# Hybrid layer: two SwiGLU FFNs around attention and causal convolution

A Trainium2 kernel in Tile, and a series of changes to it. Each change is traced through the code, then its result is given.

The kernel runs one layer over 256 tokens in two blocks of 128: a SwiGLU FFN, a mixer of sliding-window attention with sinks beside a 31-tap causal convolution, and a second FFN, each followed by a residual LayerNorm. `Steps` streams the weights through four `raw` buffers and splits each into high and low F32R parts in a ring of six, and `mm3` or its FFN form adds three products on the tensor engine into PSUM. Each `st.step()` issues the work deferred by `st.at` that has come due, up to two more splits, and the background convolution taps. `tokens_by` accumulates 512-column chunks in psB tiles and `evacuate` adds each into the SBUF residual `xt`; in its tail block 0 finishes first, so that its norm overlaps the matmuls of block 1. Tile places all semaphores and gives slots at first write, while `tc.manual_schedule(engines=ENGINES)` names all five engines.

## The inputs

The reference program's inputs, by name, type and shape:

~~~text
x: float32 [1, 256, 2048]
ffn1_w_gate: float32 [1, 2048, 5632]
ffn1_w_up: float32 [1, 2048, 5632]
ffn1_w_down: float32 [1, 5632, 2048]
ln1_g: float32 [1, 2048]
ln1_b: float32 [1, 2048]
w_in: float32 [1, 2048, 3328]
b_in: float32 [1, 3328]
attn_sinks: float32 [1, 16]
conv_dw_w: float32 [1, 31, 1024]
conv_dw_b: float32 [1, 1024]
conv_ln_g: float32 [1, 1024]
conv_ln_b: float32 [1, 1024]
w_out: float32 [1, 2048, 2048]
b_out: float32 [1, 2048]
ln2_g: float32 [1, 2048]
ln2_b: float32 [1, 2048]
ffn2_w_gate: float32 [1, 2048, 5632]
ffn2_w_up: float32 [1, 2048, 5632]
ffn2_w_down: float32 [1, 5632, 2048]
ln3_g: float32 [1, 2048]
ln3_b: float32 [1, 2048]
~~~

## The kernel

This version passes the check below.

~~~python
import math
from contextlib import ExitStack
import concourse.bass as bass
import concourse.tile as tile
from concourse import mybir
from concourse._compat import with_exitstack
from concourse.masks import make_identity
F32 = mybir.dt.float32
F32R = mybir.dt.float32r
BF16 = mybir.dt.bfloat16
I32 = mybir.dt.int32
AF = mybir.ActivationFunctionType
ALU = mybir.AluOpType
AX = mybir.AxisListType
PSUM = bass.MemoryType.PSUM
P = 128
D = 2048
S = 256
DFF = 5632
KT = D // P
JT = DFF // P
JA = 24
JT0 = 2
NC_ = D // 512
HD = 64
NT = 8
CK = 31
ALPHA = 2.0 ** 0.25
SCALE = 1.0 / math.sqrt(HD)
EPS = 1e-5
NEG = -1e30
RSQRT_SEED = float(0x5F3759DF)
RAW_BUFS = 4
RING = 6
LEAD = 4
SKEW = 6
BC = 6
ORDER = "ccqqccqqccqqcc"
TAPS = 6
HB = 5
POOL_FIRST = 3
POOL_FROM, POOL_TO, POOL_EACH = 12, 60, 2
ZB = 5
LN_AT = ((5, 0, 0), (5, 0, 1), (6, 1, 0), (6, 2, 0), (6, 1, 1), (6, 3, 0), (6, 0, 2), (6, 2, 1), (7, 3, 1), (7, 0, 2), (7, 0, 2), (8, 0, 2))
ATT = (1, 1, 2, 2, 3, 4, 5)
ENGINES = {getattr(mybir.EngineType, e) for e in ("PE", "DVE", "Activation", "Pool", "SP")}
class Steps:
    def __init__(self, nc, pool, items, pooled):
        self.nc, self.pool, self.items, self.pooled = nc, pool, items, pooled
        self.loaded = self.open = 0
        self.jobs, self.made, self.done = [], 0, 0
        self.ready, self.used, self.now = {}, 0, 0
        self.later, self.background = [], None
        self.count = 0
    def load(self):
        while self.open < RAW_BUFS and self.loaded < len(self.items):
            kind, src, dst = self.items[self.loaded]
            i = self.loaded
            self.loaded += 1
            self.open += 1
            raw = self.pool.tile([P, 2, 1024], F32, tag="raw", name=f"raw{i}", bufs=RAW_BUFS)
            if kind == "x":
                part = raw.rearrange("p a b -> p (a b)")[:, : src.shape[1] * S].rearrange("p (k n) -> p k n", n=S)
                pieces = 2 if i == 0 else 1
                n = src.shape[1] // pieces
                for a in range(pieces):
                    k = slice(a * n, (a + 1) * n)
                    self.nc.sync.dma_start(part[:, k], src[:, k])
                    self.jobs.append((None, part[:, k], dst[:, k], a == pieces - 1))
            else:
                src = src.rearrange("p (h n) -> p h n", h=2)
                if i < 4:
                    for h in range(2):
                        self.nc.sync.dma_start(raw[:, h], src[:, h])
                else:
                    self.nc.sync.dma_start(raw, src)
                for h in range(2):
                    self.jobs.append((self.count, raw[:, h], None, h == 1))
                    self.count += 1
    def split(self):
        nc = self.nc
        n, raw, dst, last = self.jobs.pop(0)
        if n is None:
            nc.scalar.copy(dst[:, :, 0, :], raw)
            nc.vector.tensor_tensor(out=dst[:, :, 1, :], in0=raw, in1=dst[:, :, 0, :].bitcast(F32), op=ALU.subtract)
        else:
            hi = self.pool.tile([P, 1024], F32R, tag="hi", name=f"hi{n}", bufs=RING)
            lo = self.pool.tile([P, 1024], F32R, tag="lo", name=f"lo{n}", bufs=RING)
            nc.scalar.copy(hi, raw)
            eng = nc.gpsimd if n in self.pooled else nc.vector
            eng.tensor_tensor(out=lo, in0=raw, in1=hi.bitcast(F32), op=ALU.subtract)
            self.ready[n] = (hi, lo)
            self.made = n + 1
        if last:
            self.open -= 1
            self.load()
    def ahead(self, most):
        while most > 0 and self.jobs:
            n = self.jobs[0][0]
            if n is not None and n >= min(self.used + LEAD, self.done + RING):
                break
            self.split()
            most -= 1
    def take(self):
        n = self.used
        self.used += 1
        while n not in self.ready:
            self.split()
        return self.ready.pop(n)
    def release(self):
        self.done += 1
    def at(self, delay, work, after=False):
        self.later.append((self.now + delay, after, work))
    def step(self):
        self.now += 1
        for after in (False, True):
            due = [x for x in self.later if x[0] <= self.now and x[1] == after]
            self.later = [x for x in self.later if not (x[0] <= self.now and x[1] == after)]
            for x in due:
                x[2]()
            if not after:
                self.ahead(2)
        if self.background is not None:
            self.background()
@with_exitstack
def hybrid_layer(
    ctx: ExitStack, tc: tile.TileContext, xT, x, wt1, wu1, wd1, win, wout, wt2, wu2, wd2,
    rows, ln_cols, b_in, b_tok, sinks, cw, cpar, out,
):
    nc = tc.nc
    const = ctx.enter_context(tc.tile_pool(name="const", bufs=1))
    wpool = ctx.enter_context(tc.tile_pool(name="wpool", bufs=1))
    act = ctx.enter_context(tc.tile_pool(name="act", bufs=1))
    small = ctx.enter_context(tc.tile_pool(name="small", bufs=4))
    psA = ctx.enter_context(tc.tile_pool(name="psA", bufs=2, space=PSUM))
    psB = ctx.enter_context(tc.tile_pool(name="psB", bufs=3, space=PSUM))
    psC = ctx.enter_context(tc.tile_pool(name="psC", bufs=1, space=PSUM))
    xcat = act.tile([P, KT, 2, S], F32R, tag="xcat", name="xcat0")
    items = []
    def add(*srcs):
        items.extend(("w", s, None) for s in srcs)
    def add_ffn(wt, wu, wd):
        for q in range(4):
            if wt is wt1:
                k = slice(4 * q, 4 * q + 4)
                items.append(("x", xT[:, k, :], xcat[:, k]))
            add(wt[q])
        for j0, j1 in ((0, JA), (JA, JT)):
            for j in range(max(j0, JT0), j1):
                add(wu[j, 0], wu[j, 1])
            for c in range(NC_):
                add(*(wd[c, g] for g in range(j0 // 4, j1 // 4)))
    add_ffn(wt1, wu1, wd1)
    first = 2 * (len(items) - 4)
    add(*(win[i] for i in range(26)))
    for half in (0, 1):
        for c in range(NC_):
            add(*(wout[c, 2 * half + g] for g in range(2)))
    second = 2 * (len(items) - 4)
    add_ffn(wt2, wu2, wd2)
    pooled = set(range(first + POOL_FROM, first + POOL_TO, POOL_EACH))
    for n in (first, second):
        pooled |= set(range(n, n + POOL_FIRST))
    st = Steps(nc, wpool, items, pooled)
    st.load()
    ident = const.tile([P, P], F32, name="ident")
    make_identity(nc, ident)
    ident_b = const.tile([P, P], BF16, name="ident_b")
    nc.gpsimd.tensor_copy(ident_b, ident)
    mask = const.tile([P, 3 * P], BF16, name="mask")
    nc.gpsimd.memset(mask, 0.0)
    for lo_, base, mult, step in ((0, 0, 1, -1), (P, -1, -1, 1), (2 * P, 0, 1, -1)):
        nc.gpsimd.affine_select(
            out=mask[:, lo_ : lo_ + P], in_=mask[:, lo_ : lo_ + P], compare_op=ALU.is_ge,
            fill=NEG, base=base, pattern=[[step, P]], channel_multiplier=mult,
        )
    bias = const.tile([P, 26], F32, name="bias")
    cw_sb = const.tile([P, NT, CK], F32, name="cw_sb")
    cp_sb = const.tile([P, 3, NT], F32, name="cp_sb")
    psink = const.tile([P, NT, 2, 2], F32, name="psink")
    nsink = const.tile([P, NT, 2, 2], F32, name="nsink")
    xt = act.tile([P, 2, D], F32, name="xt")
    def load_constants():
        nc.sync.dma_start(bias, b_in)
        nc.sync.dma_start(cw_sb, cw)
        nc.sync.dma_start(cp_sb, cpar)
        nc.sync.dma_start(
            psink, sinks.rearrange("t b h -> (t b h)").partition_broadcast(P).rearrange("p (t b h) -> p t b h", t=NT, b=2)
        )
        nc.gpsimd.tensor_scalar(out=nsink, in0=psink, scalar1=-1.0, scalar2=None, op0=ALU.mult)
    def load_tokens(b):
        nc.sync.dma_start(xt[:, b], x[b * P : (b + 1) * P, :])
        st.at(4, lambda: nc.scalar.mul(xt[:, b], xt[:, b], ALPHA))
    def row_chunk(r, c, name):
        t = act.tile([P, 512], F32, tag="bc", name=name, bufs=BC)
        nc.sync.dma_start(t, rows[r, c * 512 : (c + 1) * 512].partition_broadcast(P))
        return t
    def evacuate(ps, b, c, factor, stats):
        y = xt[:, b, c * 512 : (c + 1) * 512]
        nc.vector.scalar_tensor_tensor(out=y, in0=ps, scalar=factor, in1=y, op0=ALU.mult, op1=ALU.add)
        if stats is not None:
            nc.vector.bn_stats(out=stats[b][:, c, :], in_=y)
    def new_stats(name):
        return [small.tile([P, NC_, 6], F32, tag=f"st{b}", name=f"{name}{b}", bufs=1) for b in range(2)]
    def rsqrt(var, y, between=()):
        v = small.tile([P, 1], F32, tag="rs_v", name="rs_v")
        w = small.tile([P, 1], F32, tag="rs_w", name="rs_w")
        t = small.tile([P, 1], F32, tag="rs_t", name="rs_t")
        nc.vector.tensor_scalar(out=v, in0=var, scalar1=EPS, scalar2=None, op0=ALU.add)
        nc.vector.tensor_scalar(
            out=y.bitcast(I32), in0=v.bitcast(I32), scalar1=-0.5, scalar2=RSQRT_SEED,
            op0=ALU.mult, op1=ALU.add,
        )
        nc.vector.tensor_scalar(out=w, in0=v, scalar1=-0.5, scalar2=None, op0=ALU.mult)
        for _ in range(3):
            if between:
                between.pop(0)()
            nc.vector.tensor_scalar(out=t, in0=y, scalar1=y, scalar2=w, op0=ALU.mult, op1=ALU.mult)
            nc.vector.tensor_scalar(out=y, in0=t, scalar1=1.5, scalar2=y, op0=ALU.add, op1=ALU.mult)
    waiting = []
    def norm_to_features(b, stats, par, gcol, xc):
        mv, r = par[:, b, 0:2], par[:, b, 2:3]
        zs, tps = [], []
        def turn(c):
            if c % 2 == 0:
                tps.append(psA.tile([P, 2, 4, P], F32, tag="gu", name=f"tp{b}_{c}"))
            tp = tps[c // 2][:, c % 2]
            for k in range(4):
                nc.tensor.transpose(tp[:, k], zs[c][:, k * P : (k + 1) * P], ident)
        def scale(c):
            tp = tps[c // 2][:, c % 2]
            k4, cols = slice(4 * c, 4 * c + 4), slice(b * P, (b + 1) * P)
            full = zs[c].rearrange("p (k n) -> p k n", k=4)
            for k in range(4):
                g, be = (lnp[:, gcol + n, 4 * c + k : 4 * c + k + 1] for n in range(2))
                nc.scalar.activation(full[:, k], tp[:, k], AF.Identity, scale=g, bias=be)
            nc.scalar.copy(xc[:, k4, 0, cols], full)
            waiting.append(lambda: nc.vector.tensor_tensor(
                out=xc[:, k4, 1, cols], in0=full, in1=xc[:, k4, 0, cols].bitcast(F32), op=ALU.subtract
            ))
        def settle(most=9):
            for _ in range(min(most, len(waiting))):
                waiting.pop(0)()
        nc.vector.bn_aggr(out=mv, in_=stats[b].rearrange("p c s -> p (c s)"))
        rsqrt(mv[:, 1:2], r, waiting)
        settle()
        for c in range(NC_):
            z = act.tile([P, 512], F32, tag="z", name=f"z{b}_{c}", bufs=ZB)
            nc.vector.tensor_scalar(
                out=z, in0=xt[:, b, c * 512 : (c + 1) * 512], scalar1=mv[:, 0:1], scalar2=r,
                op0=ALU.subtract, op1=ALU.mult,
            )
            zs.append(z)
        for n, c, what in LN_AT:
            st.at(n, lambda c=c, what=what: (turn(c) if what == 0 else scale(c) if what == 1 else settle(1)))
    def residuals(par, row, more, eng, start, every):
        def scale():
            for b in range(2):
                nc.vector.tensor_scalar(
                    out=par[:, b, 3:4], in0=par[:, b, 2:3], scalar1=ALPHA, scalar2=None, op0=ALU.mult
                )
        st.at(start, scale)
        for c in range(NC_):
            at = start + 1 + c * every
            def get(c=c, at=at):
                g, be = row_chunk(row, c, f"rg{row}_{c}"), row_chunk(row + 1, c, f"rb{row}_{c}")
                bo = row_chunk(more, c, f"ro{row}_{c}") if more is not None else None
                ys = [xt[:, b, c * 512 : (c + 1) * 512] for b in range(2)]
                work = [lambda: nc.scalar.mul(be, be, ALPHA)]
                if more is not None:
                    work.append(lambda: eng.tensor_tensor(out=be, in0=be, in1=bo, op=ALU.add))
                for b in range(2):
                    work.append(lambda b=b: nc.vector.tensor_scalar(
                        out=ys[b], in0=ys[b], scalar1=par[:, b, 0:1], scalar2=par[:, b, 3:4],
                        op0=ALU.subtract, op1=ALU.mult,
                    ))
                    work.append(lambda b=b: eng.tensor_tensor(out=ys[b], in0=ys[b], in1=g, op=ALU.mult))
                    work.append(lambda b=b: eng.tensor_tensor(out=ys[b], in0=ys[b], in1=be, op=ALU.add))
                for n, x_ in enumerate(work):
                    st.at(2 + n, x_, True)
            st.at(at, get, True)
    def norm_to_rows(b, stats, par, gb, store):
        mv, r = par[:, b, 0:2], par[:, b, 2:3]
        nc.vector.bn_aggr(out=mv, in_=stats[b].rearrange("p c s -> p (c s)"))
        def scaled(c):
            y = xt[:, b, c * 512 : (c + 1) * 512]
            nc.vector.scalar_tensor_tensor(
                out=y, in0=y, scalar=mv[:, 0:1], in1=gb[c][0], op0=ALU.subtract, op1=ALU.mult
            )
        scaled(0)
        rsqrt(mv[:, 1:2], r, [lambda c=c: scaled(c) for c in range(1, NC_)])
        for c in range(NC_):
            y = xt[:, b, c * 512 : (c + 1) * 512]
            nc.vector.scalar_tensor_tensor(out=y, in0=y, scalar=r, in1=gb[c][1], op0=ALU.mult, op1=ALU.add)
            store(b, c, y)
    def mm3(ps, s_hi, s_lo, m_hi, m_lo, start, stop):
        nc.tensor.matmul(ps, s_hi, m_hi, start=start, stop=False)
        nc.tensor.matmul(ps, s_hi, m_lo, start=False, stop=False)
        nc.tensor.matmul(ps, s_lo, m_hi, start=False, stop=stop)
    def token_mm(ps, lhs, k0, t, nk, b, w):
        for q in range(2):
            k = 2 * t + q
            at = (slice(None), k0 + k, slice(b * P, (b + 1) * P))
            n = slice(q * 512, (q + 1) * 512)
            mm3(ps, lhs[0][at], lhs[1][at], w[0][:, n], w[1][:, n], k == 0, k == nk - 1)
    def token_group(xc, skew):
        lhs = (xc[:, :, 0, :], xc[:, :, 1, :])
        ps = [psB.tile([P, 512], F32, tag="acc", name=f"grp{b}") for b in range(2)]
        held = []
        for t in range(skew):
            held.append(st.take())
            token_mm(ps[0], lhs, 0, t, KT, 0, held[t])
            st.step()
        for t in range(skew):
            token_mm(ps[1], lhs, 0, t, KT, 1, held[t])
            st.release()
            st.step()
        for t in range(skew, KT // 2):
            w = st.take()
            for b in range(2):
                token_mm(ps[b], lhs, 0, t, KT, b, w)
            st.release()
            st.step()
        return ps
    def tokens_by(lhs, k0, nk, factor, stats, finish):
        half = nk // 2
        order = [(c, t) for c in range(NC_) for t in range(half)]
        skew = SKEW if finish is not None else 0
        held, sums = [], {}
        for n, (c, t) in enumerate(order):
            if t == 0:
                sums[c] = [psB.tile([P, 512], F32, tag="acc", name=f"acc{b}") for b in range(2)]
            w = st.take()
            token_mm(sums[c][0], lhs, k0, t, nk, 0, w)
            if t == half - 1:
                evacuate(sums[c][0], 0, c, factor, stats)
            if n >= len(order) - skew:
                held.append((c, t, w))
            else:
                token_mm(sums[c][1], lhs, k0, t, nk, 1, w)
                st.release()
            if t == half - 1 and not held:
                evacuate(sums[c][1], 1, c, factor, stats)
            if n == len(order) - 1 and skew:
                finish(0)
            st.step()
        for n, (c, t, w) in enumerate(held):
            token_mm(sums[c][1], lhs, k0, t, nk, 1, w)
            st.release()
            if t == half - 1:
                evacuate(sums[c][1], 1, c, factor, stats)
            if n == skew - 1:
                finish(1)
            st.step()
    def ffn(xc, tag, skew, begun, prepare, finish):
        with tc.tile_pool(name=f"ffn{tag}", bufs=2) as pool:
            for part, (j0, j1) in enumerate(((0, JA), (JA, JT))):
                n = j1 - j0
                hh = pool.tile([P, JA, S], F32R, tag="hh", name=f"hh{part}", bufs=1)
                hl = pool.tile([P, JA, S], F32R, tag="hl", name=f"hl{part}", bufs=1)
                if part == 0:
                    ps = token_group(xc, skew)
                    tp = psA.tile([P, 2, 512], F32, tag="gu", name="tph")
                    hts = []
                    def swiglu(ps=ps, hts=hts, pool=pool):
                        for b in range(2):
                            sl = pool.tile([P, S], F32, tag="sl", name="slt")
                            nc.scalar.activation(sl, ps[b][:, :S], AF.Silu)
                            ht = pool.tile([P, S], F32, tag="hf", name="ht")
                            nc.vector.tensor_tensor(out=ht, in0=sl, in1=ps[b][:, S:], op=ALU.mult)
                            hts.append(ht)
                    def turn(tp=tp, hts=hts, hh=hh, hl=hl):
                        for b in range(2):
                            for i in range(JT0):
                                nc.tensor.transpose(
                                    tp[:, i, b * P : (b + 1) * P], hts[b][:, i * P : (i + 1) * P], ident
                                )
                        nc.scalar.copy(hh[:, :JT0], tp[:, :, :S])
                        nc.vector.tensor_tensor(
                            out=hl[:, :JT0], in0=tp[:, :, :S], in1=hh[:, :JT0].bitcast(F32), op=ALU.subtract
                        )
                    swiglu()
                    st.at(2, turn)
                    begun()
                for j in range(JT0 if part == 0 else 0, n):
                    gu = psA.tile([P, 2, 512], F32, tag="gu", name="gu")
                    for m in range(2):
                        for h in range(2):
                            hi, lo = st.take()
                            for q in range(8):
                                k = 8 * h + q
                                w = slice(q * P, (q + 1) * P)
                                nc.tensor.matmul(
                                    gu[:, m, :], hi[:, w], xc[:, k].rearrange("p a n -> p (a n)"),
                                    start=k == 0, stop=False,
                                )
                                nc.tensor.matmul(
                                    gu[:, m, S:], lo[:, w], xc[:, k, 0, :], start=False, stop=k == KT - 1,
                                )
                            st.release()
                            if (m, h) != (1, 1):
                                st.step()
                    corr = pool.tile([P, 2, S], F32, tag="corr", name="corr")
                    both = pool.tile([P, 2, S], F32, tag="both", name="both")
                    sl = pool.tile([P, S], F32, tag="sl", name="sl")
                    hf = pool.tile([P, S], F32, tag="hf", name="hf")
                    def gate(gu=gu, corr=corr, both=both, sl=sl):
                        nc.scalar.copy(corr, gu[:, :, S:])
                        nc.vector.tensor_tensor(out=both, in0=gu[:, :, :S], in1=corr, op=ALU.add)
                    def swish(both=both, sl=sl, hf=hf):
                        nc.scalar.activation(sl, both[:, 0], AF.Silu)
                        nc.vector.tensor_tensor(out=hf, in0=sl, in1=both[:, 1], op=ALU.mult)
                    def split(j=j, hf=hf, hh=hh, hl=hl):
                        nc.scalar.copy(hh[:, j], hf)
                        nc.vector.tensor_tensor(
                            out=hl[:, j], in0=hf, in1=hh[:, j].bitcast(F32), op=ALU.subtract
                        )
                    gate()
                    st.at(1, swish, True)
                    st.at(2, split, True)
                    st.step()
                if part == 1:
                    prepare(pool)
                stats = new_stats(f"st{tag}") if part == 1 else None
                tokens_by((hh, hl), 0, n, 0.5, stats, (lambda b: finish(b, stats)) if part == 1 else None)
    def params(name):
        return small.tile([P, 2, 4], F32, tag=name, name=name, bufs=1)
    lnp = const.tile([P, 4, KT], F32, name="lnp")
    def begun1():
        load_constants()
        nc.sync.dma_start(lnp, ln_cols)
        for b in range(2):
            st.at(8 + 4 * b, lambda b=b: load_tokens(b))
    x1 = act.tile([P, KT, 2, S], F32R, tag="xcat", name="xcat1")
    par1, par2, par3 = params("par1"), params("par2"), params("par3")
    ffn(xcat, "1", 0, begun1, lambda pool: None, lambda b, s: norm_to_features(b, s, par1, 0, x1))
    x2 = mixer(tc, nc, locals())
    rows3 = []
    def prepare3(pool):
        for c in range(NC_):
            g = pool.tile([P, 512], F32, tag=("corr", "both")[c % 2], name=f"g3{c}")
            nc.sync.dma_start(g, rows[5, c * 512 : (c + 1) * 512].partition_broadcast(P))
            rows3.append((g, row_chunk(6, c, f"b3{c}")))
    def store(b, c, y):
        nc.sync.dma_start(out[b * P : (b + 1) * P, c * 512 : (c + 1) * 512], y)
    ffn(
        x2, "2", SKEW, lambda: residuals(par2, 3, None, nc.vector, 4, 4), prepare3,
        lambda b, s: norm_to_rows(b, s, par3, rows3, store),
    )
def mixer(tc, nc, env):
    act, small, psA, psB, st = env["act"], env["small"], env["psA"], env["psB"], env["st"]
    xt, x1, mm3, tokens_by = env["xt"], env["x1"], env["mm3"], env["tokens_by"]
    bias, cw_sb, cp_sb, nsink, psink = (env[k] for k in ("bias", "cw_sb", "cp_sb", "nsink", "psink"))
    ident, ident_b, mask = env["ident"], env["ident_b"], env["mask"]
    blk = [slice(b * P, (b + 1) * P) for b in range(2)]
    with tc.tile_pool(name="mix", bufs=1) as pool:
        mh = pool.tile([P, 2 * NT, S], F32R, name="mh")
        ml = pool.tile([P, 2 * NT, S], F32R, name="ml")
        cv = pool.tile([P, NT, S], F32, name="cv")
        bk = act.tile([P, 512], F32, tag="bc", name="bk", bufs=BC)
        nc.sync.dma_start(bk, env["b_tok"].partition_broadcast(P))
        grp = env["token_group"](x1, SKEW)
        kvq = pool.tile([P, 2, 512], F32, name="kvq")
        kT = pool.tile([P, S], F32, name="kT")
        qTs = {t: pool.tile([P, S], F32, tag="qT", name="qT", bufs=3) for t in range(2)}
        v = [kvq[:, b, P : 2 * P] for b in range(2)]
        for b in range(2):
            nc.vector.tensor_tensor(out=kvq[:, b], in0=grp[b], in1=bk, op=ALU.add)
        def turn_first():
            tq = psA.tile([P, 2, 512], F32, tag="gu", name="tq")
            for b in range(2):
                for n, col in enumerate((0, 2, 3)):
                    nc.tensor.transpose(
                        tq[:, n // 2, (n % 2) * S + b * P : (n % 2) * S + (b + 1) * P],
                        kvq[:, b, col * P : (col + 1) * P], ident,
                    )
            nc.scalar.copy(kT, tq[:, 0, :S])
            nc.scalar.copy(qTs[0], tq[:, 0, S:])
            nc.scalar.copy(qTs[1], tq[:, 1, :S])
            attend(0)
            st.at(3, lambda: attend(1))
        st.at(1, turn_first)
        env["residuals"](env["par1"], 0, 2, nc.gpsimd, 3, 8)
        def features(ps):
            for half in range(2):
                w = st.take()
                for q in range(8):
                    k = 8 * half + q
                    n = slice(q * P, (q + 1) * P)
                    mm3(ps, w[0][:, n], w[1][:, n], x1[:, k, 0, :], x1[:, k, 1, :], k == 0, k == KT - 1)
                st.release()
                if half == 0:
                    st.step()
        hcs = [pool.tile([P, CK - 1 + S], F32, name=f"hc{i}") for i in range(HB)]
        for hc in hcs:
            nc.gpsimd.memset(hc[:, : CK - 1], 0.0)
        chains, todo = [], []
        def taps(n=TAPS):
            while n > 0:
                if not chains:
                    if len(todo) < 2:
                        return
                    for u in range(2):
                        i, hc = todo.pop(0)
                        acc = cv[:, i] if u else env["psC"].tile([P, S], F32, tag="conv", name="conv")
                        chains.append([lambda k=k, i=i, hc=hc, acc=acc: tap(k, i, hc, acc) for k in range(CK)])
                for chain in chains[:]:
                    chain.pop(0)()
                    n -= 1
                    if not chain:
                        chains.remove(chain)
        def tap(k, i, hc, acc):
            if k == 0:
                nc.scalar.activation(
                    acc, hc[:, :S], AF.Identity, scale=cw_sb[:, i, 0:1], bias=cp_sb[:, 0, i : i + 1]
                )
            else:
                nc.vector.scalar_tensor_tensor(
                    out=acc if k < CK - 1 else cv[:, i], in0=hc[:, k : k + S], scalar=cw_sb[:, i, k : k + 1],
                    in1=acc, op0=ALU.mult, op1=ALU.add,
                )
        def glu(i, ps):
            hc = hcs[i % HB]
            sg = pool.tile([P, S], F32, tag="sg", name="sg", bufs=2)
            nc.scalar.activation(sg, ps[:, S:], AF.Sigmoid, bias=bias[:, 18 + i : 19 + i])
            nc.vector.scalar_tensor_tensor(
                out=hc[:, CK - 1 :], in0=ps[:, :S], scalar=bias[:, 10 + i : 11 + i], in1=sg,
                op0=ALU.add, op1=ALU.mult,
            )
            todo.append((i, hc))
        spans = [slice(0, P), slice(P, 3 * P)]
        def attend(i):
            qT = qTs.pop(i)
            sc = psA.tile([P, 2, 512], F32, tag="gu", name="sc")
            for h in range(2):
                r = slice(h * HD, (h + 1) * HD)
                nc.tensor.matmul(sc[:, h, : 3 * P], ident_b, mask, start=True, stop=False)
                nc.tensor.matmul(sc[:, h, :P], qT[r, :P], kT[r, :P], start=False, stop=False)
                nc.tensor.matmul(sc[:, h, P : 3 * P], qT[r, P:], kT[r, :], start=False, stop=True)
            mx = small.tile([P, 2, 2], F32, tag="mx", name="mx")
            nm = small.tile([P, 2, 2], F32, tag="nm", name="nm")
            se = small.tile([P, 2, 2], F32, tag="se", name="se")
            sm = small.tile([P, 2, 2], F32, tag="sm", name="sm")
            pr = pool.tile([P, 2, 3 * P], F32, tag="pr", name="pr", bufs=2)
            pT = pool.tile([P, 2, 3 * P], F32, tag="pT", name="pT", bufs=2)
            tps = []
            def most():
                for b in range(2):
                    nc.vector.tensor_reduce(out=mx[:, b], in_=sc[:, :, spans[b]], axis=AX.X, op=ALU.max)
                nc.vector.scalar_tensor_tensor(
                    out=nm, in0=mx, scalar=-SCALE, in1=nsink[:, i], op0=ALU.mult, op1=ALU.min
                )
                nc.vector.tensor_tensor(out=se, in0=psink[:, i], in1=nm, op=ALU.add)
            def exps():
                for h in range(2):
                    for b in range(2):
                        nc.scalar.activation(
                            pr[:, h, spans[b]], sc[:, h, spans[b]], AF.Exp, bias=nm[:, b, h : h + 1], scale=SCALE,
                            accum_out=sm[:, b, h : h + 1],
                        )
                nc.scalar.activation(se, se, AF.Exp)
            def shares():
                nc.vector.tensor_tensor(out=sm, in0=sm, in1=se, op=ALU.add)
                nc.vector.reciprocal(sm, sm)
            def divide():
                for h in range(2):
                    for b in range(2):
                        nc.scalar.mul(pr[:, h, spans[b]], pr[:, h, spans[b]], sm[:, b, h : h + 1])
            def turn():
                tp = psA.tile([P, 2, 512], F32, tag="gu", name="tp")
                for h in range(2):
                    for n in range(3):
                        nc.tensor.transpose(
                            tp[:, h, n * P : (n + 1) * P], pr[:, h, n * P : (n + 1) * P], ident
                        )
                nc.scalar.copy(pT, tp[:, :, : 3 * P])
                tps.append(tp)
            def values():
                o = tps[0][:, :, 3 * P :]
                for h in range(2):
                    r = slice(h * HD, (h + 1) * HD)
                    nc.tensor.matmul(o[r, 0], v[0][:, r], pT[:, h, :P], start=True, stop=True)
                    nc.tensor.matmul(o[r, 1], v[0][:, r], pT[:, h, P : 2 * P], start=True, stop=False)
                    nc.tensor.matmul(o[r, 1], v[1][:, r], pT[:, h, 2 * P :], start=False, stop=True)
            def keep():
                o = tps[0][:, :, 3 * P :]
                m = [x_[:, i].rearrange("p (b n) -> p b n", b=2) for x_ in (mh, ml)]
                nc.scalar.copy(m[0], o)
                nc.vector.tensor_tensor(out=m[1], in0=o, in1=m[0].bitcast(F32), op=ALU.subtract)
            for n, (work, after) in zip(
                ATT, ((most, False), (exps, True), (shares, False), (divide, True), (turn, False), (values, False), (keep, False))
            ):
                st.at(n, work, after)
        st.background = taps
        nconv, nq = 0, 2
        for kind in ORDER:
            ps = psB.tile([P, 512], F32, tag="acc", name=f"in_{kind}")
            features(ps[:, :S])
            if kind == "c":
                st.step()
                features(ps[:, S:])
                glu(nconv, ps)
                nconv += 1
                st.step()
            else:
                qTs[nq] = pool.tile([P, S], F32, tag="qT", name="qT", bufs=3)
                nc.scalar.activation(qTs[nq], ps[:, :S], AF.Identity, bias=bias[:, nq : nq + 1])
                st.at(2, lambda i=nq: attend(i))
                nq += 1
                st.step()
        while st.later and any(x_[0] - st.now < 12 for x_ in st.later):
            st.step()
        def channel_norm(b):
            tk = psA.tile([P, 2, 512], F32, tag="gu", name="tk")
            cst = small.tile([P, 2, 6], F32, tag="cst", name="cst")
            mv = small.tile([P, 2], F32, tag="mv", name=f"cmv{b}")
            r = small.tile([P, 1], F32, tag="cr", name=f"cr{b}")
            for i in range(NT):
                nc.tensor.transpose(
                    tk[:, i // 4, (i % 4) * P : (i % 4 + 1) * P], cv[:, i, blk[b]], ident
                )
            def normed():
                for c in range(2):
                    nc.vector.bn_stats(out=cst[:, c], in_=tk[:, c])
                nc.vector.bn_aggr(out=mv, in_=cst.rearrange("p c s -> p (c s)"))
                env["rsqrt"](mv[:, 1:2], r)
                for c in range(2):
                    nc.vector.tensor_scalar(
                        out=cv[:, 4 * c : 4 * c + 4, blk[b]], in0=tk[:, c].rearrange("p (i n) -> p i n", i=4),
                        scalar1=mv[:, 0:1], scalar2=r, op0=ALU.subtract, op1=ALU.mult,
                    )
            def swish():
                zt = psA.tile([P, 2, 512], F32, tag="gu", name="zt")
                for i in range(NT):
                    nc.tensor.transpose(zt[:, i // 4, (i % 4) * P : (i % 4 + 1) * P], cv[:, i, blk[b]], ident)
                for c in range(2):
                    sw = act.tile([P, 4, P], F32, tag="z", name="sw", bufs=ZB)
                    for n in range(4):
                        i = 4 * c + n
                        nc.scalar.activation(
                            sw[:, n], zt[:, c, n * P : (n + 1) * P], AF.Silu,
                            bias=cp_sb[:, 2, i : i + 1], scale=cp_sb[:, 1, i : i + 1],
                        )
                    m = [x_[:, NT + 4 * c : NT + 4 * c + 4, blk[b]] for x_ in (mh, ml)]
                    nc.scalar.copy(m[0], sw)
                    nc.vector.tensor_tensor(out=m[1], in0=sw, in1=m[0].bitcast(F32), op=ALU.subtract)
            st.at(1, normed)
            st.at(3, swish)
        def conv_end():
            if chains or todo:
                return taps()
            st.background = None
            channel_norm(0)
            st.at(1, lambda: channel_norm(1))
        st.background = conv_end
        tokens_by((mh, ml), 0, NT, 1.0, None, None)
        while st.background is not None:
            st.step()
        while any(x_[0] - st.now < 8 for x_ in st.later):
            st.step()
        stats = env["new_stats"]("stm")
        x2 = act.tile([P, KT, 2, S], F32R, tag="xcat", name="xcat2")
        tokens_by(
            (mh, ml), NT, NT, 1.0, stats, lambda b: env["norm_to_features"](b, stats, env["par2"], 2, x2)
        )
    return x2
def _layout(inputs):
    import numpy as np
    f = {k: np.asarray(v) for k, v in inputs.items()}
    x = f["x"][0]
    def cols(w, n):
        return w.reshape(KT, P, n, P).transpose(2, 1, 0, 3).reshape(n, P, KT * P)
    def rows_of(w):
        n = w.shape[0] // (4 * P)
        m = w.shape[1] // 512
        return w.reshape(n, 4, P, m, 512).transpose(3, 0, 2, 1, 4).reshape(m, n, P, 2048)
    def up(g, u):
        return np.stack([cols(g, JT), cols(u, JT)], axis=1)
    def up_tok(g, u):
        return rows_of(np.concatenate([g[:, : JT0 * P], u[:, : JT0 * P]], axis=1))[0]
    heads = np.stack([np.arange(NT), np.arange(NT) + NT], axis=1)
    qcols = (heads.reshape(-1)[:, None] * HD + np.arange(HD)).reshape(-1)
    order = np.concatenate([qcols, np.arange(1024, 3328)])
    w_in, b_in = f["w_in"][0][:, order], f["b_in"][0][order]
    win = cols(w_in, 26)
    seq, nc_, nq = [], 0, 2
    for kind in ORDER:
        if kind == "c":
            seq += [10 + nc_, 18 + nc_]
            nc_ += 1
        else:
            seq.append(nq)
            nq += 1
    first = np.concatenate([np.arange(1024, 1280), np.arange(2 * P)])
    w_out = f["w_out"][0]
    w_out = np.concatenate([w_out[qcols], w_out[1024:]], axis=0)
    return {
        "xT": x.T.reshape(KT, P, S).transpose(1, 0, 2),
        "x": x,
        "wt1": up_tok(f["ffn1_w_gate"][0], f["ffn1_w_up"][0]),
        "wu1": up(f["ffn1_w_gate"][0], f["ffn1_w_up"][0]),
        "wd1": rows_of(f["ffn1_w_down"][0]),
        "win": np.concatenate([rows_of(w_in[:, first])[0], win[seq]]),
        "wout": rows_of(w_out),
        "wt2": up_tok(f["ffn2_w_gate"][0], f["ffn2_w_up"][0]),
        "wu2": up(f["ffn2_w_gate"][0], f["ffn2_w_up"][0]),
        "wd2": rows_of(f["ffn2_w_down"][0]),
        "rows": np.stack([f[k][0] for k in ("ln1_g", "ln1_b", "b_out", "ln2_g", "ln2_b", "ln3_g", "ln3_b")]),
        "ln_cols": np.stack(
            [f[k][0].reshape(KT, P).T for k in ("ln1_g", "ln1_b", "ln2_g", "ln2_b")], axis=1
        ),
        "b_in": b_in.reshape(26, P).T,
        "b_tok": b_in[first],
        "sinks": np.stack([f["attn_sinks"][0].reshape(2, NT).T] * 2, axis=1),
        "cw": f["conv_dw_w"][0].T.reshape(NT, P, CK).transpose(1, 0, 2),
        "cpar": np.stack([f[k][0].reshape(NT, P).T for k in ("conv_dw_b", "conv_ln_g", "conv_ln_b")], axis=1),
    }
def kernel(**inputs):
    import numpy as np
    import concourse.bacc as bacc
    from concourse.bass_utils import run_bass_kernel_spmd as run
    nc = bacc.Bacc("TRN2", target_bir_lowering=False, num_devices=1, dynamic_dma_scratch_size=1024)
    arrays, args = {}, []
    for name, a in _layout(inputs).items():
        a = np.ascontiguousarray(a)
        arrays[f"in_{name}"] = a
        args.append(nc.dram_tensor(f"in_{name}", a.shape, mybir.dt.from_np(a.dtype), kind="ExternalInput").ap())
    args.append(nc.dram_tensor("out_0", (S, D), F32, kind="ExternalOutput").ap())
    with tile.TileContext(nc) as tc:
        with tc.manual_schedule(engines=ENGINES):
            hybrid_layer(tc, *args)
    r = run(nc, [arrays], core_ids=[0])
    return r.results[0]["out_0"].reshape(1, S, D)
~~~

## The check

Each version is built for the chip and then run in the instruction-level simulator with its race detector on. The run must end, and the outputs must be finite and agree with the reference within bounds. A version can fail by a data race (a PSUM bank conflict among them), a semaphore race, a deadlock, NaN or inf, wrong values, a read of memory that it has not written, or a refusal by the build. The simulator fills memory that was never written with NaN and refuses most reads of bytes that still belong to an earlier tile. Tile gives a tile its slot at its first write; tiles of one tag take their slots in the order in which the code first writes them, while other ready work may be reordered; a deadlock over slots is found when the kernel is built.

## Change 1, to the kernel above

~~~diff
--- before.py
+++ after.py
@@ -35,8 +35,8 @@
 LEAD = 4
 SKEW = 6
 BC = 6
-ORDER = "ccqqccqqccqqcc"
-TAPS = 6
+ORDER = "ccqccqccqqqccq"
+TAPS = 4
 HB = 5
 POOL_FIRST = 3
 POOL_FROM, POOL_TO, POOL_EACH = 12, 60, 2
@@ -133,8 +133,7 @@
     act = ctx.enter_context(tc.tile_pool(name="act", bufs=1))
     small = ctx.enter_context(tc.tile_pool(name="small", bufs=4))
     psA = ctx.enter_context(tc.tile_pool(name="psA", bufs=2, space=PSUM))
-    psB = ctx.enter_context(tc.tile_pool(name="psB", bufs=3, space=PSUM))
-    psC = ctx.enter_context(tc.tile_pool(name="psC", bufs=1, space=PSUM))
+    psB = ctx.enter_context(tc.tile_pool(name="psB", bufs=4, space=PSUM))
     xcat = act.tile([P, KT, 2, S], F32R, tag="xcat", name="xcat0")
     items = []
     def add(*srcs):
@@ -253,32 +252,32 @@
             zs.append(z)
         for n, c, what in LN_AT:
             st.at(n, lambda c=c, what=what: (turn(c) if what == 0 else scale(c) if what == 1 else settle(1)))
+    def residual(b, c, par, g, bb, eng):
+        y = xt[:, b, c * 512 : (c + 1) * 512]
+        if eng is nc.vector:
+            eng.scalar_tensor_tensor(out=y, in0=y, scalar=par[:, b, 0:1], in1=g, op0=ALU.subtract, op1=ALU.mult)
+            eng.scalar_tensor_tensor(out=y, in0=y, scalar=par[:, b, 3:4], in1=bb, op0=ALU.mult, op1=ALU.add)
+        else:
+            nc.vector.tensor_scalar(
+                out=y, in0=y, scalar1=par[:, b, 0:1], scalar2=par[:, b, 3:4], op0=ALU.subtract, op1=ALU.mult
+            )
+            eng.tensor_tensor(out=y, in0=y, in1=g, op=ALU.mult)
+            eng.tensor_tensor(out=y, in0=y, in1=bb, op=ALU.add)
     def residuals(par, row, more, eng, start, every):
         def scale():
             for b in range(2):
-                nc.vector.tensor_scalar(
-                    out=par[:, b, 3:4], in0=par[:, b, 2:3], scalar1=ALPHA, scalar2=None, op0=ALU.mult
-                )
+                eng.tensor_scalar(out=par[:, b, 3:4], in0=par[:, b, 2:3], scalar1=ALPHA, scalar2=None, op0=ALU.mult)
         st.at(start, scale)
         for c in range(NC_):
-            at = start + 1 + c * every
-            def get(c=c, at=at):
+            def get(c=c):
                 g, be = row_chunk(row, c, f"rg{row}_{c}"), row_chunk(row + 1, c, f"rb{row}_{c}")
-                bo = row_chunk(more, c, f"ro{row}_{c}") if more is not None else None
-                ys = [xt[:, b, c * 512 : (c + 1) * 512] for b in range(2)]
-                work = [lambda: nc.scalar.mul(be, be, ALPHA)]
+                eng.tensor_scalar(out=be, in0=be, scalar1=ALPHA, scalar2=None, op0=ALU.mult)
                 if more is not None:
-                    work.append(lambda: eng.tensor_tensor(out=be, in0=be, in1=bo, op=ALU.add))
+                    bo = row_chunk(more, c, f"ro{row}_{c}")
+                    eng.tensor_tensor(out=be, in0=be, in1=bo, op=ALU.add)
                 for b in range(2):
-                    work.append(lambda b=b: nc.vector.tensor_scalar(
-                        out=ys[b], in0=ys[b], scalar1=par[:, b, 0:1], scalar2=par[:, b, 3:4],
-                        op0=ALU.subtract, op1=ALU.mult,
-                    ))
-                    work.append(lambda b=b: eng.tensor_tensor(out=ys[b], in0=ys[b], in1=g, op=ALU.mult))
-                    work.append(lambda b=b: eng.tensor_tensor(out=ys[b], in0=ys[b], in1=be, op=ALU.add))
-                for n, x_ in enumerate(work):
-                    st.at(2 + n, x_, True)
-            st.at(at, get, True)
+                    st.at(1 + b, lambda b=b: residual(b, c, par, g, be, eng), True)
+            st.at(start + 1 + c * every, get, True)
     def norm_to_rows(b, stats, par, gb, store):
         mv, r = par[:, b, 0:2], par[:, b, 2:3]
         nc.vector.bn_aggr(out=mv, in_=stats[b].rearrange("p c s -> p (c s)"))
@@ -332,15 +331,15 @@
                 sums[c] = [psB.tile([P, 512], F32, tag="acc", name=f"acc{b}") for b in range(2)]
             w = st.take()
             token_mm(sums[c][0], lhs, k0, t, nk, 0, w)
-            if t == half - 1:
-                evacuate(sums[c][0], 0, c, factor, stats)
             if n >= len(order) - skew:
                 held.append((c, t, w))
             else:
                 token_mm(sums[c][1], lhs, k0, t, nk, 1, w)
                 st.release()
-            if t == half - 1 and not held:
-                evacuate(sums[c][1], 1, c, factor, stats)
+            if t == half - 1:
+                evacuate(sums[c][0], 0, c, factor, stats)
+                if not held:
+                    evacuate(sums[c][1], 1, c, factor, stats)
             if n == len(order) - 1 and skew:
                 finish(0)
             st.step()
@@ -491,19 +490,16 @@
                 st.release()
                 if half == 0:
                     st.step()
-        hcs = [pool.tile([P, CK - 1 + S], F32, name=f"hc{i}") for i in range(HB)]
-        for hc in hcs:
-            nc.gpsimd.memset(hc[:, : CK - 1], 0.0)
         chains, todo = [], []
         def taps(n=TAPS):
             while n > 0:
                 if not chains:
                     if len(todo) < 2:
                         return
+                    sums = psB.tile([P, 2, S], F32, tag="acc", name="conv")
                     for u in range(2):
                         i, hc = todo.pop(0)
-                        acc = cv[:, i] if u else env["psC"].tile([P, S], F32, tag="conv", name="conv")
-                        chains.append([lambda k=k, i=i, hc=hc, acc=acc: tap(k, i, hc, acc) for k in range(CK)])
+                        chains.append([lambda k=k, i=i, hc=hc, acc=sums[:, u]: tap(k, i, hc, acc) for k in range(CK)])
                 for chain in chains[:]:
                     chain.pop(0)()
                     n -= 1
@@ -520,7 +516,8 @@
                     in1=acc, op0=ALU.mult, op1=ALU.add,
                 )
         def glu(i, ps):
-            hc = hcs[i % HB]
+            hc = pool.tile([P, CK - 1 + S], F32, tag="hc", name=f"hc{i}", bufs=HB)
+            nc.gpsimd.memset(hc[:, : CK - 1], 0.0)
             sg = pool.tile([P, S], F32, tag="sg", name="sg", bufs=2)
             nc.scalar.activation(sg, ps[:, S:], AF.Sigmoid, bias=bias[:, 18 + i : 19 + i])
             nc.vector.scalar_tensor_tensor(
~~~

This change reorders the projections, sets TAPS to 4, moves the convolution accumulators from psC and `cv` into a psB `acc` tile, allocates `hc` per `glu` call, regroups the residual arithmetic and defers `evacuate`. Two things are to be checked: whether every psB `acc` tile finds a slot without waiting on work queued behind it, and whether each `hc` slot's last tap is issued before `glu` reuses that slot.

A psB `acc` tile is 2 KiB, one bank, so psB takes four banks beside the four of psA. `taps` makes a new `sums` only when `chains` is empty, so one convolution tile is open at a time. The ORDER loop holds one `ps`, which `glu` or the `qTs` activation reads before the next is written; `tokens_by` holds two. That is at most 1 + 2 of four slots, and a next `sums[c]` waits only for an `evacuate` already issued at `t == half - 1`.

Number the steps from the ORDER loop. A `c` takes four, with `glu` after its third, and a `q` takes two. TAPS = 4 gives each of two chains two taps per step. `glu(1)` follows step 7, so pair 0/1 runs in steps 8 to 23; pair 2/3 starts in 23 and ends in 38.

With HB = 5, `glu(5)`, `glu(6)` and `glu(7)` follow steps 27, 37 and 41 and need the slots of `hc` 0, 1 and 2. Their last taps stand in steps 23, 23 and 38, so each `memset` waits only on earlier work.

Verdict: it passes the check.

Result: the version passed the check.

## Change 2, on top of change 1

~~~diff
--- before.py
+++ after.py
@@ -133,7 +133,8 @@
     act = ctx.enter_context(tc.tile_pool(name="act", bufs=1))
     small = ctx.enter_context(tc.tile_pool(name="small", bufs=4))
     psA = ctx.enter_context(tc.tile_pool(name="psA", bufs=2, space=PSUM))
-    psB = ctx.enter_context(tc.tile_pool(name="psB", bufs=4, space=PSUM))
+    psB = ctx.enter_context(tc.tile_pool(name="psB", bufs=3, space=PSUM))
+    psC = ctx.enter_context(tc.tile_pool(name="psC", bufs=1, space=PSUM))
     xcat = act.tile([P, KT, 2, S], F32R, tag="xcat", name="xcat0")
     items = []
     def add(*srcs):
~~~

This change cuts psB from four buffers to three and declares a one-buffer PSUM pool psC, while the convolution `sums` tile stays in psB. Two things are to be checked: whether the convolution tile and the open `features` or `tokens_by` tiles never need more than three `acc` slots, and whether `sums[3][1]` obtains a slot while `sums[2][1]` is still held in the skewed tail of `tokens_by`.

No tile is made in psC, so psA's four banks and psB's three fit in eight. In the ORDER loop one `ps` is open beside one `sums`: two slots. The mixer's first `tokens_by` has `finish` None, hence `skew` 0, and opens two tiles beside the convolution: three. At `t == half - 1` it issues both `evacuate` calls before the next chunk's first matmul, so that matmul waits on queued work. A later `sums` is made only when `chains` is empty, after its predecessor's tap 30 has read that tile, so it can take the freed slot.

The second `tokens_by` starts after `while st.background is not None`, with no convolution tile left. Here `half` is 4, and entries 10 to 15 of 16 are held: (2,2), (2,3) and (3,0) to (3,3). `sums[2][0]` is evacuated at entry 11 and `sums[3][0]` is first written at 12, so two are live. `sums[3][1]` is first written in the third held iteration, after the second has evacuated `sums[2][1]`. Even with both others live it is only the third tile.

Verdict: it passes the check.

Result: the version passed the check.

## Change 3, on top of change 1

~~~diff
--- before.py
+++ after.py
@@ -37,11 +37,11 @@
 BC = 6
 ORDER = "ccqccqccqqqccq"
 TAPS = 4
-HB = 5
-POOL_FIRST = 3
+HB = 6
 POOL_FROM, POOL_TO, POOL_EACH = 12, 60, 2
-ZB = 5
+ZB = 4
 LN_AT = ((5, 0, 0), (5, 0, 1), (6, 1, 0), (6, 2, 0), (6, 1, 1), (6, 3, 0), (6, 0, 2), (6, 2, 1), (7, 3, 1), (7, 0, 2), (7, 0, 2), (8, 0, 2))
+ACT_K = 3
 ATT = (1, 1, 2, 2, 3, 4, 5)
 ENGINES = {getattr(mybir.EngineType, e) for e in ("PE", "DVE", "Activation", "Pool", "SP")}
 class Steps:
@@ -155,12 +155,8 @@
     for half in (0, 1):
         for c in range(NC_):
             add(*(wout[c, 2 * half + g] for g in range(2)))
-    second = 2 * (len(items) - 4)
     add_ffn(wt2, wu2, wd2)
-    pooled = set(range(first + POOL_FROM, first + POOL_TO, POOL_EACH))
-    for n in (first, second):
-        pooled |= set(range(n, n + POOL_FIRST))
-    st = Steps(nc, wpool, items, pooled)
+    st = Steps(nc, wpool, items, set(range(first + POOL_FROM, first + POOL_TO, POOL_EACH)))
     st.load()
     ident = const.tile([P, P], F32, name="ident")
     make_identity(nc, ident)
@@ -229,13 +225,17 @@
         def scale(c):
             tp = tps[c // 2][:, c % 2]
             k4, cols = slice(4 * c, 4 * c + 4), slice(b * P, (b + 1) * P)
-            full = zs[c].rearrange("p (k n) -> p k n", k=4)
             for k in range(4):
                 g, be = (lnp[:, gcol + n, 4 * c + k : 4 * c + k + 1] for n in range(2))
-                nc.scalar.activation(full[:, k], tp[:, k], AF.Identity, scale=g, bias=be)
-            nc.scalar.copy(xc[:, k4, 0, cols], full)
+                if k < ACT_K:
+                    nc.scalar.activation(tp[:, k], tp[:, k], AF.Identity, scale=g, bias=be)
+                else:
+                    nc.vector.tensor_scalar(
+                        out=tp[:, k], in0=tp[:, k], scalar1=g, scalar2=be, op0=ALU.mult, op1=ALU.add
+                    )
+            nc.scalar.copy(xc[:, k4, 0, cols], tp)
             waiting.append(lambda: nc.vector.tensor_tensor(
-                out=xc[:, k4, 1, cols], in0=full, in1=xc[:, k4, 0, cols].bitcast(F32), op=ALU.subtract
+                out=xc[:, k4, 1, cols], in0=tp, in1=xc[:, k4, 0, cols].bitcast(F32), op=ALU.subtract
             ))
         def settle(most=9):
             for _ in range(min(most, len(waiting))):
@@ -266,18 +266,29 @@
     def residuals(par, row, more, eng, start, every):
         def scale():
             for b in range(2):
-                eng.tensor_scalar(out=par[:, b, 3:4], in0=par[:, b, 2:3], scalar1=ALPHA, scalar2=None, op0=ALU.mult)
+                nc.vector.tensor_scalar(
+                    out=par[:, b, 3:4], in0=par[:, b, 2:3], scalar1=ALPHA, scalar2=None, op0=ALU.mult
+                )
         st.at(start, scale)
         for c in range(NC_):
-            def get(c=c):
+            at = start + 1 + c * every
+            def get(c=c, at=at):
                 g, be = row_chunk(row, c, f"rg{row}_{c}"), row_chunk(row + 1, c, f"rb{row}_{c}")
-                eng.tensor_scalar(out=be, in0=be, scalar1=ALPHA, scalar2=None, op0=ALU.mult)
+                bo = row_chunk(more, c, f"ro{row}_{c}") if more is not None else None
+                ys = [xt[:, b, c * 512 : (c + 1) * 512] for b in range(2)]
+                work = [lambda: nc.scalar.mul(be, be, ALPHA)]
                 if more is not None:
-                    bo = row_chunk(more, c, f"ro{row}_{c}")
-                    eng.tensor_tensor(out=be, in0=be, in1=bo, op=ALU.add)
+                    work.append(lambda: eng.tensor_tensor(out=be, in0=be, in1=bo, op=ALU.add))
                 for b in range(2):
-                    st.at(1 + b, lambda b=b: residual(b, c, par, g, be, eng), True)
-            st.at(start + 1 + c * every, get, True)
+                    work.append(lambda b=b: nc.vector.tensor_scalar(
+                        out=ys[b], in0=ys[b], scalar1=par[:, b, 0:1], scalar2=par[:, b, 3:4],
+                        op0=ALU.subtract, op1=ALU.mult,
+                    ))
+                    work.append(lambda b=b: eng.tensor_tensor(out=ys[b], in0=ys[b], in1=g, op=ALU.mult))
+                    work.append(lambda b=b: eng.tensor_tensor(out=ys[b], in0=ys[b], in1=be, op=ALU.add))
+                for n, x_ in enumerate(work):
+                    st.at(2 + n, x_, True)
+            st.at(at, get, True)
     def norm_to_rows(b, stats, par, gb, store):
         mv, r = par[:, b, 0:2], par[:, b, 2:3]
         nc.vector.bn_aggr(out=mv, in_=stats[b].rearrange("p c s -> p (c s)"))
@@ -331,6 +342,8 @@
                 sums[c] = [psB.tile([P, 512], F32, tag="acc", name=f"acc{b}") for b in range(2)]
             w = st.take()
             token_mm(sums[c][0], lhs, k0, t, nk, 0, w)
+            if t == half - 1:
+                evacuate(sums[c][0], 0, c, factor, stats)
             if n >= len(order) - skew:
                 held.append((c, t, w))
             else:
@@ -461,7 +474,7 @@
         grp = env["token_group"](x1, SKEW)
         kvq = pool.tile([P, 2, 512], F32, name="kvq")
         kT = pool.tile([P, S], F32, name="kT")
-        qTs = {t: pool.tile([P, S], F32, tag="qT", name="qT", bufs=3) for t in range(2)}
+        qTs = {t: pool.tile([P, S], F32, tag="qT", name="qT", bufs=4) for t in range(2)}
         v = [kvq[:, b, P : 2 * P] for b in range(2)]
         for b in range(2):
             nc.vector.tensor_tensor(out=kvq[:, b], in0=grp[b], in1=bk, op=ALU.add)
@@ -600,7 +613,7 @@
                 nconv += 1
                 st.step()
             else:
-                qTs[nq] = pool.tile([P, S], F32, tag="qT", name="qT", bufs=3)
+                qTs[nq] = pool.tile([P, S], F32, tag="qT", name="qT", bufs=4)
                 nc.scalar.activation(qTs[nq], ps[:, :S], AF.Identity, bias=bias[:, nq : nq + 1])
                 st.at(2, lambda i=nq: attend(i))
                 nq += 1
~~~

This change scales the transposed norm in place in PSUM, resizes the `hc`, `z` and `qT` rings, drops POOL_FIRST, spreads the residual work over steps and adds an `evacuate` call in `tokens_by`. Two things are to be checked: whether each `z` slot is released by `turn` before `finish(1)` needs it, and whether `tokens_by` adds each `sums[c][0]` into `xt` exactly once.

`finish(0)` writes four `z` tiles, all that ZB = 4 allows. One step of the main loop and five of the held loop follow before `n == skew - 1` calls `finish(1)`, six steps later. LN_AT places `turn(0)` at delay 5 and the other three turns at delay 6, so all four are issued by then. `scale` now works on `tp` in place, which leaves the transposes as the only readers of `zs[c]`. The new `z` writes wait only on queued tensor-engine work, and this place holds.

In `tokens_by` the added lines call `evacuate(sums[c][0], 0, c, factor, stats)` right after the block 0 `token_mm`. The version it starts from already has that call under `if t == half - 1:` after the block 1 work, and it is still there.

`evacuate` computes `y = ps * factor + y` in place on `xt`. Each `sums[c][0]` is therefore added twice: an FFN with factor 0.5 contributes 1.0 times its sum, and the mixer 2.0 times, in tokens 0 to 127. The ALPHA-scaled residual is not doubled, so the norms cannot cancel it, and the output is wrong.

Verdict: it gives wrong values.

Result: the version gave wrong values.

~~~text
output 0 (1, 256, 2048): relative error 2.635e-01 (under 2e-2 is asked for); farthest at (0, 82, 215): 41.354042053222656 for 1.8182367086410522
~~~

## Change 4, on top of change 1

~~~diff
--- before.py
+++ after.py
@@ -35,8 +35,8 @@
 LEAD = 4
 SKEW = 6
 BC = 6
-ORDER = "ccqccqccqqqccq"
-TAPS = 4
+ORDER = "ccqqccqqccqqcc"
+TAPS = 6
 HB = 5
 POOL_FIRST = 3
 POOL_FROM, POOL_TO, POOL_EACH = 12, 60, 2
~~~

This change sets ORDER to `ccqqccqqccqqcc` and TAPS to 6, leaving the pools and the convolution tile in psB as they are. Two things are to be checked: whether the last tap on each `hc` slot is issued before `glu` reuses that slot, and whether each convolution `sums` tile obtains an `acc` slot in psB beside the open projection tiles.

Number the steps from the ORDER loop: a `c` takes four, with `glu` after the third, and a `q` takes two. TAPS = 6 gives three rounds of two chains per step, so 31 taps span eleven steps. Pair 0/1 starts in step 8 after `glu(1)` and ends in 18. `glu(3)` follows step 19, so pair 2/3 runs from 20 to 30; `glu(5)` follows 31, so pair 4/5 runs from 32 to 42.

With HB = 5, `glu(5)`, `glu(6)` and `glu(7)` follow steps 31, 39 and 43. They reuse the slots of `hc` 0, 1 and 2, whose last taps were issued in steps 18, 18 and 30. No `memset` waits on a later tap.

Every pair starts in the step right after a `glu`, when the last `ps` already has its reader queued, so `sums` finds a slot in psB. While it lives, a projection holds one more. Pair 6/7 starts in step 44 and runs on into the first `tokens_by`, which opens two: three of four slots. The following chunk waits only on evacuations issued before it.

Verdict: it passes the check.

Result: the version passed the check.

## Change 5, on top of change 1

~~~diff
--- before.py
+++ after.py
@@ -331,6 +331,8 @@
                 sums[c] = [psB.tile([P, 512], F32, tag="acc", name=f"acc{b}") for b in range(2)]
             w = st.take()
             token_mm(sums[c][0], lhs, k0, t, nk, 0, w)
+            if t == half - 1:
+                evacuate(sums[c][0], 0, c, factor, stats)
             if n >= len(order) - skew:
                 held.append((c, t, w))
             else:
~~~

This change adds, in `tokens_by`, an `evacuate` of `sums[c][0]` directly after that block's last `token_mm` and before the work on block 1. Two things are to be checked: whether the last matmul into `sums[c][0]` is issued before `evacuate` reads it, and whether each `sums[c][0]` is added into `xt` exactly once.

The added call stands after `token_mm(sums[c][0], lhs, k0, t, nk, 0, w)` under `t == half - 1`. That call covers k = nk - 2 and nk - 1, so its last matmul carries `stop` and completes the chunk. `evacuate` reads the same tile on the vector engine, and Tile orders that read after the matmuls issued before it. The first place holds: the new call sees the full sum.

The version it starts from already evacuates block 0 further down. After the block 1 branch, `if t == half - 1:` runs `evacuate(sums[c][0], 0, c, factor, stats)` again, and nothing makes either call conditional on the other. The tile is not rewritten between them. Both execute `y = ps * factor + y` in place on `xt`, so each of the four chunks is added twice, eight additions where four are due.

An FFN with factor 0.5 thus adds 1.0 times its sum, and the mixer with factor 1.0 adds 2.0 times, for tokens 0 to 127; block 1 still gets one. The residual term stays single, so no norm removes the error, and the output is wrong.

Verdict: it gives wrong values.

Result: the version gave wrong values.

~~~text
output 0 (1, 256, 2048): relative error 2.635e-01 (under 2e-2 is asked for); farthest at (0, 82, 215): 41.35404586791992 for 1.8182367086410522
~~~

## Change 6, on top of change 1

~~~diff
--- before.py
+++ after.py
@@ -37,11 +37,11 @@
 BC = 6
 ORDER = "ccqccqccqqqccq"
 TAPS = 4
-HB = 5
-POOL_FIRST = 3
+HB = 6
 POOL_FROM, POOL_TO, POOL_EACH = 12, 60, 2
-ZB = 5
+ZB = 4
 LN_AT = ((5, 0, 0), (5, 0, 1), (6, 1, 0), (6, 2, 0), (6, 1, 1), (6, 3, 0), (6, 0, 2), (6, 2, 1), (7, 3, 1), (7, 0, 2), (7, 0, 2), (8, 0, 2))
+ACT_K = 3
 ATT = (1, 1, 2, 2, 3, 4, 5)
 ENGINES = {getattr(mybir.EngineType, e) for e in ("PE", "DVE", "Activation", "Pool", "SP")}
 class Steps:
@@ -155,12 +155,8 @@
     for half in (0, 1):
         for c in range(NC_):
             add(*(wout[c, 2 * half + g] for g in range(2)))
-    second = 2 * (len(items) - 4)
     add_ffn(wt2, wu2, wd2)
-    pooled = set(range(first + POOL_FROM, first + POOL_TO, POOL_EACH))
-    for n in (first, second):
-        pooled |= set(range(n, n + POOL_FIRST))
-    st = Steps(nc, wpool, items, pooled)
+    st = Steps(nc, wpool, items, set(range(first + POOL_FROM, first + POOL_TO, POOL_EACH)))
     st.load()
     ident = const.tile([P, P], F32, name="ident")
     make_identity(nc, ident)
@@ -229,13 +225,17 @@
         def scale(c):
             tp = tps[c // 2][:, c % 2]
             k4, cols = slice(4 * c, 4 * c + 4), slice(b * P, (b + 1) * P)
-            full = zs[c].rearrange("p (k n) -> p k n", k=4)
             for k in range(4):
                 g, be = (lnp[:, gcol + n, 4 * c + k : 4 * c + k + 1] for n in range(2))
-                nc.scalar.activation(full[:, k], tp[:, k], AF.Identity, scale=g, bias=be)
-            nc.scalar.copy(xc[:, k4, 0, cols], full)
+                if k < ACT_K:
+                    nc.scalar.activation(tp[:, k], tp[:, k], AF.Identity, scale=g, bias=be)
+                else:
+                    nc.vector.tensor_scalar(
+                        out=tp[:, k], in0=tp[:, k], scalar1=g, scalar2=be, op0=ALU.mult, op1=ALU.add
+                    )
+            nc.scalar.copy(xc[:, k4, 0, cols], tp)
             waiting.append(lambda: nc.vector.tensor_tensor(
-                out=xc[:, k4, 1, cols], in0=full, in1=xc[:, k4, 0, cols].bitcast(F32), op=ALU.subtract
+                out=xc[:, k4, 1, cols], in0=tp, in1=xc[:, k4, 0, cols].bitcast(F32), op=ALU.subtract
             ))
         def settle(most=9):
             for _ in range(min(most, len(waiting))):
@@ -322,35 +322,35 @@
             st.step()
         return ps
     def tokens_by(lhs, k0, nk, factor, stats, finish):
-        half = nk // 2
-        order = [(c, t) for c in range(NC_) for t in range(half)]
-        skew = SKEW if finish is not None else 0
-        held, sums = [], {}
-        for n, (c, t) in enumerate(order):
-            if t == 0:
-                sums[c] = [psB.tile([P, 512], F32, tag="acc", name=f"acc{b}") for b in range(2)]
-            w = st.take()
-            token_mm(sums[c][0], lhs, k0, t, nk, 0, w)
-            if n >= len(order) - skew:
-                held.append((c, t, w))
+        for c in range(NC_):
+            ps = [psB.tile([P, 512], F32, tag="acc", name=f"acc{b}") for b in range(2)]
+            held = []
+            skew = min(SKEW, nk // 2) if finish is not None and c == NC_ - 1 else 0
+            for t in range(nk // 2):
+                w = st.take()
+                token_mm(ps[0], lhs, k0, t, nk, 0, w)
+                if t >= nk // 2 - skew:
+                    held.append((t, w))
+                else:
+                    token_mm(ps[1], lhs, k0, t, nk, 1, w)
+                    st.release()
+                if t < nk // 2 - 1:
+                    st.step()
+            evacuate(ps[0], 0, c, factor, stats)
+            if skew:
+                finish(0)
             else:
-                token_mm(sums[c][1], lhs, k0, t, nk, 1, w)
+                evacuate(ps[1], 1, c, factor, stats)
+            st.step()
+            for n, (t, w) in enumerate(held):
+                token_mm(ps[1], lhs, k0, t, nk, 1, w)
                 st.release()
-            if t == half - 1:
-                evacuate(sums[c][0], 0, c, factor, stats)
-                if not held:
-                    evacuate(sums[c][1], 1, c, factor, stats)
-            if n == len(order) - 1 and skew:
-                finish(0)
-            st.step()
-        for n, (c, t, w) in enumerate(held):
-            token_mm(sums[c][1], lhs, k0, t, nk, 1, w)
-            st.release()
-            if t == half - 1:
-                evacuate(sums[c][1], 1, c, factor, stats)
-            if n == skew - 1:
+                if n < skew - 1:
+                    st.step()
+            if skew:
+                evacuate(ps[1], 1, c, factor, stats)
                 finish(1)
-            st.step()
+                st.step()
     def ffn(xc, tag, skew, begun, prepare, finish):
         with tc.tile_pool(name=f"ffn{tag}", bufs=2) as pool:
             for part, (j0, j1) in enumerate(((0, JA), (JA, JT))):
@@ -461,7 +461,7 @@
         grp = env["token_group"](x1, SKEW)
         kvq = pool.tile([P, 2, 512], F32, name="kvq")
         kT = pool.tile([P, S], F32, name="kT")
-        qTs = {t: pool.tile([P, S], F32, tag="qT", name="qT", bufs=3) for t in range(2)}
+        qTs = {t: pool.tile([P, S], F32, tag="qT", name="qT", bufs=4) for t in range(2)}
         v = [kvq[:, b, P : 2 * P] for b in range(2)]
         for b in range(2):
             nc.vector.tensor_tensor(out=kvq[:, b], in0=grp[b], in1=bk, op=ALU.add)
@@ -600,7 +600,7 @@
                 nconv += 1
                 st.step()
             else:
-                qTs[nq] = pool.tile([P, S], F32, tag="qT", name="qT", bufs=3)
+                qTs[nq] = pool.tile([P, S], F32, tag="qT", name="qT", bufs=4)
                 nc.scalar.activation(qTs[nq], ps[:, :S], AF.Identity, bias=bias[:, nq : nq + 1])
                 st.at(2, lambda i=nq: attend(i))
                 nq += 1
~~~

This change scales the transposed norm in place in PSUM, resizes the `hc`, `z` and `qT` rings, drops POOL_FIRST and rewrites `tokens_by` so that only the last column chunk is skewed. Two things are to be checked: whether the `z` writes of `finish(1)` can get their slots without a circular wait, and whether both halves of `x2` are written before `token_group` reads them.

In the mixer's last `tokens_by`, nk is 8, so `min(SKEW, nk // 2)` is 4. `finish(0)` fills all four `z` slots; one step plus three held steps pass before `finish(1)` queues four `z` writes on the vector engine. LN_AT issues `turn(0)` at delay 5 and the others at 6, so none has been issued. The next step's `turn(0)` frees one slot for c = 0; c = 1 needs `turn(1)`.

`tokens_by` then returns, and `token_group` issues its first `token_mm` before the step that holds `turn(1)`. That matmul reads the high half of `x2`, written by `nc.scalar.copy(xc[:, k4, 0, cols], tp)`, which needs the k = 3 `nc.vector.tensor_scalar`, queued behind the blocked `z` write. The Trainium skill's "PSUM — Partial Sum Buffer" states that VectorE is strict FIFO and matmuls start in program order, and `tc.manual_schedule(engines=ENGINES)` keeps each engine's instructions in the written order, so the circle closes. Later `split` subtractions queue there too, so the four `raw` slots stay held.

The second place also breaks: that `token_mm` precedes the `settle` writing the low half. The slot deadlock stops the build first.

Verdict: it deadlocks.

Result: the version deadlocked.

~~~text
DeadlockException: Deadlock detected!
Tile raw184_8947 (needed by I-8948, InstDMACopy from kernel.py::76) is waiting for a slot of tag 'raw' of pool 'wpool' (bufs=4); all of that tag's slots are held by raw180_8722, raw181_8760, raw182_8784, raw183_8841.
Tile z1_1_8872 (needed by I-8873, InstTensorScalarPtr from kernel.py::248) is waiting for a slot of tag 'z' of pool 'act' (bufs=4); all of that tag's slots are held by z0_1_8815, z0_2_8817, z0_3_8819, z1_0_8870.
If the tiles on a line above must be live at the same time, raise bufs= for their tag or give some of them another tag.
  line 726, in kernel: with tile.TileContext(nc) as tc:
~~~

## Change 7, on top of change 1

~~~diff
--- before.py
+++ after.py
@@ -37,11 +37,11 @@
 BC = 6
 ORDER = "ccqccqccqqqccq"
 TAPS = 4
-HB = 5
-POOL_FIRST = 3
+HB = 6
 POOL_FROM, POOL_TO, POOL_EACH = 12, 60, 2
-ZB = 5
+ZB = 4
 LN_AT = ((5, 0, 0), (5, 0, 1), (6, 1, 0), (6, 2, 0), (6, 1, 1), (6, 3, 0), (6, 0, 2), (6, 2, 1), (7, 3, 1), (7, 0, 2), (7, 0, 2), (8, 0, 2))
+ACT_K = 3
 ATT = (1, 1, 2, 2, 3, 4, 5)
 ENGINES = {getattr(mybir.EngineType, e) for e in ("PE", "DVE", "Activation", "Pool", "SP")}
 class Steps:
@@ -155,12 +155,8 @@
     for half in (0, 1):
         for c in range(NC_):
             add(*(wout[c, 2 * half + g] for g in range(2)))
-    second = 2 * (len(items) - 4)
     add_ffn(wt2, wu2, wd2)
-    pooled = set(range(first + POOL_FROM, first + POOL_TO, POOL_EACH))
-    for n in (first, second):
-        pooled |= set(range(n, n + POOL_FIRST))
-    st = Steps(nc, wpool, items, pooled)
+    st = Steps(nc, wpool, items, set(range(first + POOL_FROM, first + POOL_TO, POOL_EACH)))
     st.load()
     ident = const.tile([P, P], F32, name="ident")
     make_identity(nc, ident)
@@ -229,13 +225,17 @@
         def scale(c):
             tp = tps[c // 2][:, c % 2]
             k4, cols = slice(4 * c, 4 * c + 4), slice(b * P, (b + 1) * P)
-            full = zs[c].rearrange("p (k n) -> p k n", k=4)
             for k in range(4):
                 g, be = (lnp[:, gcol + n, 4 * c + k : 4 * c + k + 1] for n in range(2))
-                nc.scalar.activation(full[:, k], tp[:, k], AF.Identity, scale=g, bias=be)
-            nc.scalar.copy(xc[:, k4, 0, cols], full)
+                if k < ACT_K:
+                    nc.scalar.activation(tp[:, k], tp[:, k], AF.Identity, scale=g, bias=be)
+                else:
+                    nc.vector.tensor_scalar(
+                        out=tp[:, k], in0=tp[:, k], scalar1=g, scalar2=be, op0=ALU.mult, op1=ALU.add
+                    )
+            nc.scalar.copy(xc[:, k4, 0, cols], tp)
             waiting.append(lambda: nc.vector.tensor_tensor(
-                out=xc[:, k4, 1, cols], in0=full, in1=xc[:, k4, 0, cols].bitcast(F32), op=ALU.subtract
+                out=xc[:, k4, 1, cols], in0=tp, in1=xc[:, k4, 0, cols].bitcast(F32), op=ALU.subtract
             ))
         def settle(most=9):
             for _ in range(min(most, len(waiting))):
@@ -461,7 +461,7 @@
         grp = env["token_group"](x1, SKEW)
         kvq = pool.tile([P, 2, 512], F32, name="kvq")
         kT = pool.tile([P, S], F32, name="kT")
-        qTs = {t: pool.tile([P, S], F32, tag="qT", name="qT", bufs=3) for t in range(2)}
+        qTs = {t: pool.tile([P, S], F32, tag="qT", name="qT", bufs=4) for t in range(2)}
         v = [kvq[:, b, P : 2 * P] for b in range(2)]
         for b in range(2):
             nc.vector.tensor_tensor(out=kvq[:, b], in0=grp[b], in1=bk, op=ALU.add)
@@ -600,7 +600,7 @@
                 nconv += 1
                 st.step()
             else:
-                qTs[nq] = pool.tile([P, S], F32, tag="qT", name="qT", bufs=3)
+                qTs[nq] = pool.tile([P, S], F32, tag="qT", name="qT", bufs=4)
                 nc.scalar.activation(qTs[nq], ps[:, :S], AF.Identity, bias=bias[:, nq : nq + 1])
                 st.at(2, lambda i=nq: attend(i))
                 nq += 1
~~~

This change scales the transposed norm in place in PSUM, split between the scalar and vector engines, sets HB to 6, ZB to 4 and the `qT` buffers to 4, and drops POOL_FIRST. Two things are to be checked: whether four `z` slots suffice when `finish(1)` writes the second block, and whether each `tp` keeps its psA slot until its deferred subtraction in `waiting` has read it.

`finish(0)` writes four `z` tiles into four slots. The held list has six entries in both tails that call `norm_to_features`, so the main loop's step and five held steps pass before `n == skew - 1` calls `finish(1)`. LN_AT issues `turn(0)` at delay 5 and turns 1, 2 and 3 at delay 6. All are on the tensor queue before the new `z` writes, and with `scale` working on `tp` the transposes are the last readers of `zs[c]`. Each slot comes free through earlier work.

Block 0 uses both psA slots: one `tp` tile for chunks 0 and 1, one for 2 and 3. Counted from `finish(0)`, step 6 issues the subtraction of chunk 0. `finish(1)` passes `waiting` to `rsqrt`, which issues those of chunks 1 and 2, and step 7 issues that of chunk 3.

Block 1's `turn(0)` and `turn(2)` come in steps 11 and 12, after every reader of the tile they replace. Its own four `settle(1)` calls end in step 14. The next stage's psA tile comes after `token_group`'s 14 steps, which begin past step 7, so no reader is left behind.

Verdict: it passes the check.

Result: the version passed the check.
